# A change to a kernel

A Trainium2 kernel in Tile for eight cores. Each change is traced through the code before it is run; then its result is given, and at the end why.

## The inputs

From the reference program:

~~~python
D_MODEL = 1024
BATCH = 1
SEQ = 1024
DEPTH = 1
HEAD_DIM = 64
N_HEADS = D_MODEL // HEAD_DIM
N_HEADS_SB = N_HEADS // 2
N_HEADS_DIL = N_HEADS - N_HEADS_SB
D_SB = N_HEADS_SB * HEAD_DIM
D_DIL = N_HEADS_DIL * HEAD_DIM
D_IN = 3 * D_SB + 3 * D_DIL
D_FF = 2816
DILATED_PATTERNS = ((128, 1), (512, 4), (2048, 16))
BLOCK = 128
ROPE_THETA = 10000.0
RMS_EPS = 1e-6
HALF_STEP = 0.5
kernel_name = 'hybrid_stickbreak_dilated_macaron'
_drawn_inputs = setup_float32
def setup_float32(seed: int = 0) -> dict:
    key = jax.random.key(0)
    ks = jax.random.split(key, 16)
    def normal(k, shape, scale):
        return jax.random.normal(k, shape, jnp.float32) * scale
    def gain(k, shape):
        return 1.0 + 0.02 * jax.random.normal(k, shape, jnp.float32)
    dm, df = D_MODEL ** -0.5, D_FF ** -0.5
    return {
        'x': normal(ks[0], (BATCH, SEQ, D_MODEL), 1.0),
        'ffn1_norm': gain(ks[1], (DEPTH, D_MODEL)),
        'ffn1_w_gate': normal(ks[2], (DEPTH, D_MODEL, D_FF), dm),
        'ffn1_w_up': normal(ks[3], (DEPTH, D_MODEL, D_FF), dm),
        'ffn1_w_down': normal(ks[4], (DEPTH, D_FF, D_MODEL), df),
        'mix_norm': gain(ks[5], (DEPTH, D_MODEL)),
        'w_in': normal(ks[6], (DEPTH, D_MODEL, D_IN), dm),
        'sb_out_norm': gain(ks[7], (DEPTH, D_SB)),
        'dil_out_norm': gain(ks[8], (DEPTH, D_DIL)),
        'w_out': normal(ks[9], (DEPTH, D_MODEL, D_MODEL), dm),
        'ffn2_norm': gain(ks[10], (DEPTH, D_MODEL)),
        'ffn2_w_gate': normal(ks[11], (DEPTH, D_MODEL, D_FF), dm),
        'ffn2_w_up': normal(ks[12], (DEPTH, D_MODEL, D_FF), dm),
        'ffn2_w_down': normal(ks[13], (DEPTH, D_FF, D_MODEL), df),
        'final_norm': gain(ks[14], (D_MODEL,)),
    }
def setup_float32(seed=0):
    import zlib
    import numpy as np
    out = dict(_drawn_inputs(seed))
    spreads = {}
    factors = {'ffn1_norm': 5.052,
     'sb_out_norm': 5.703,
     'dil_out_norm': 5.956,
     'ffn2_norm': 8.0,
     'final_norm': 2.873}
    for name, (base, spread) in spreads.items():
        noise = np.random.default_rng([zlib.crc32(name.encode()), seed]).standard_normal(out[name].shape)
        drawn = base * np.exp(spread * noise) if base else spread * noise
        out[name] = jnp.asarray(drawn.astype(out[name].dtype))
    for name, factor in factors.items():
        out[name] = (out[name] * factor).astype(out[name].dtype)
    return out
def setup_inputs():
    return {k: jnp.asarray(v).astype(jnp.bfloat16) for k, v in setup_float32(0).items()}
~~~

## The kernel

This version passes the check below.

~~~python
import numpy as np
import ml_dtypes
import concourse.bass as bass
import concourse.tile as tile
from concourse import mybir
from concourse.libnrt import (
    PhysicalAddress,
    get_dma_mask_from_physical,
    logical_to_physical_core_id,
)
BF = mybir.dt.bfloat16
FP = mybir.dt.float16
F32 = mybir.dt.float32
I32 = mybir.dt.int32
ALU = mybir.AluOpType
ACT = mybir.ActivationFunctionType
AX = mybir.AxisListType
ENG = mybir.EngineType
GROUPS = [list(range(8))]
D, S, EPS = 1024, 1024, 1e-6
NK = 8
NM = 11
def input_shard_spec():
    return {
        "ffn1_w_gate": (None, None, "hbm"),
        "ffn1_w_up": (None, None, "hbm"),
        "ffn1_w_down": (None, "hbm", None),
        "ffn2_w_gate": (None, None, "hbm"),
        "ffn2_w_up": (None, None, "hbm"),
        "ffn2_w_down": (None, "hbm", None),
    }
def _tables():
    half = 32
    inv = 10000.0 ** (-np.arange(half, dtype=np.float64) / half)
    ang = np.arange(S, dtype=np.float64)[None, :] * inv[:, None]
    cos = np.concatenate([np.cos(ang)] * 2, 0)
    sin = np.concatenate([np.sin(ang)] * 2, 0)
    one = np.ones((64, S))
    cos = np.concatenate([one, cos], 0)
    sin = np.concatenate([0.0 * one, sin], 0)
    ql = np.arange(128)[:, None]
    u = np.arange(S)[None, :]
    d = 896 + ql - u
    c = ((d >= 0) & (d <= 128)).astype(int)
    c = c + ((d >= 0) & (d <= 512) & (d % 4 == 0)) + ((d >= 0) & (d % 16 == 0))
    lnc = np.where(c > 0, 8.0 * np.log(np.maximum(c, 1)), -1e30).astype(np.float32)
    kp = np.arange(128)[:, None]
    kk = np.arange(128)[None, :]
    fold = (kp % 64 == kk % 64).astype(np.float32) / 1024
    tri = -(kp >= kk).astype(np.float16)
    ones = -np.ones((128, 128), np.float16)
    big = (1024.0 * np.eye(128)).astype(np.float16)
    neg = np.where(kp >= kk, -60000.0, 0.0).astype(np.float16)
    perm = np.zeros((128, 128), np.float32)
    for a in range(32):
        perm[64 + a + 32, 64 + a] = -1.0
        perm[64 + a, 64 + a + 32] = 1.0
    blk = np.zeros((128, 128), np.float32)
    blk[:64, 0] = 1.0 / 512
    blk[64:, 1] = 1.0 / 512
    ident = np.eye(128, dtype=np.float32)
    h = np.concatenate([tri, ones, big, neg], 1)
    b = np.concatenate([ident, perm, blk], 1).astype(ml_dtypes.bfloat16)
    cs = np.concatenate([cos, sin], 1).astype(ml_dtypes.bfloat16)
    return h, b, cs, lnc, fold
def _route(arm, to_rank):
    rank = arm.logical % 8
    dst = logical_to_physical_core_id(arm.logical - rank + to_rank(rank), arm.node_id_4)
    mask = get_dma_mask_from_physical(int(arm) % 128, dst)
    return PhysicalAddress.from_phys(dst, node_id=arm.node_id_4), rank, mask
class Flag:
    def __init__(self):
        self.t = None
class Order:
    LAT = {"PE": 0.3, "ACT": 0.2, "DVE": 0.15, "POOL": 0.1}
    AGAIN = {"PE": 0.0, "ACT": 0.1, "DVE": 0.07, "POOL": 0.0}
    def __init__(self, slots):
        self.free = dict.fromkeys(self.LAT, 0.0)
        self.slots = {k: [0.0] * n for k, n in slots.items()}
        self.turn = dict.fromkeys(slots, 0)
        self.held = {k: [] for k in slots}
        self.tasks = []
        self.table = None
        self.now = 0.0
        self.cur = None
        self.mode = "F"
    @staticmethod
    def _mode(q):
        return q[3] if len(q) > 3 else "F"
    def spawn(self, gen, prio=5, at=None):
        t = {"g": gen, "r": self.now if at is None else at, "p": prio, "q": None, "end": 0.0}
        t["same"], t["eng"] = t["r"], None
        self.tasks.append(t)
        self._advance(t)
    def _advance(self, t):
        prev, self.cur = self.cur, t
        try:
            t["q"] = next(t["g"])
        except StopIteration:
            self.tasks.remove(t)
        self.cur = prev
    def set(self, flag, delay=0.0):
        flag.t = self.cur["r"] + delay
    def rel(self, tag):
        k = self.held[tag].pop(0)
        self.slots[tag][k] = self.cur["end"]
    def run(self):
        while self.tasks:
            moved = True
            while moved:
                moved = False
                for t in list(self.tasks):
                    if t not in self.tasks:
                        continue
                    q = t["q"]
                    if q[0] == "wait" and q[1].t is not None:
                        t["r"] = max(t["r"], q[1].t)
                        t["same"] = max(t["same"], q[1].t)
                        self._advance(t)
                        moved = True
            best = None
            for t in self.tasks:
                q = t["q"]
                if q[0] == "op":
                    st = max(t["same"] if q[1] == t["eng"] else t["r"], self.free[q[1]])
                    if q[1] == "ACT" and len(q) > 3 and q[3] != self.table:
                        st += 1.3
                elif q[0] == "acq":
                    k = self.turn[q[1]]
                    if self.slots[q[1]][k] is None:
                        continue
                    st = max(t["r"], self.slots[q[1]][k])
                else:
                    continue
                late = 0.12 * t["p"]
                if q[0] == "op" and q[1] == "PE" and self._mode(q) != self.mode:
                    late += 0.4
                key = (st + late, t["p"])
                if best is None or key < best[0]:
                    best = (key, st, t)
            assert best is not None, [t["q"] for t in self.tasks]
            _, st, t = best
            q = t["q"]
            if q[0] == "acq":
                k = self.turn[q[1]]
                self.slots_free = self.slots[q[1]][k]
                self.turn[q[1]] = (k + 1) % len(self.slots[q[1]])
                self.slots[q[1]][k] = None
                self.held[q[1]].append(k)
                t["r"] = max(t["r"], st)
                t["same"] = max(t["same"], self.slots_free)
            else:
                self.now = st
                e = st + q[2]
                self.free[q[1]] = e
                if q[1] == "PE":
                    if self._mode(q) != self.mode:
                        self.mode = self._mode(q)
                        self.free[q[1]] = e = e + 0.11
                elif len(q) > 3:
                    self.table = q[3]
                t["end"] = e
                t["r"] = e + self.LAT[q[1]]
                t["eng"], t["same"] = q[1], e + self.AGAIN[q[1]]
            self._advance(t)
def kernel(tc: tile.TileContext, ins: dict, outs: list) -> None:
    nc = tc.nc
    with (
        tc.sbuf_pool(name="const", bufs=1) as cp,
        tc.sbuf_pool(name="wts", bufs=1) as wp,
        tc.sbuf_pool(name="act", bufs=1) as ap,
        tc.psum_pool(name="ps", bufs=1) as ps,
    ):
        sh = {}
        for h in range(2):
            sh["rx1", h] = ap.tile([128, 512], BF, name=f"rx1_{h}")
            sh["rx3", h] = ap.tile([128, 512], BF, name=f"rx3_{h}")
            sh["xall", h] = ap.tile([128, 8, NK, 64], BF, name=f"xall_{h}")
            sh["oall", h] = ap.tile([128, 8, 64], BF, name=f"oall_{h}")
            sh["xa", h] = ap.tile([128, 2, NK, 64], BF, name=f"xa_{h}")
        with tc.collective(
            replica_groups=GROUPS, shared_outs=[t[:] for t in sh.values()], sems=12
        ) as cc:
            with tc.manual_schedule(
                engines={ENG.PE, ENG.Activation, ENG.DVE, ENG.Pool}
            ):
                _body(nc, tc, cc, ins, outs[0], cp, wp, ap, ps, sh)
def _body(nc, tc, cc, ins, out, cp, wp, ap, ps, sh):
    th, tb, tcs, tln, tfo = _tables()
    th_d = nc.inline_tensor(th, name="tab_h")
    tb_d = nc.inline_tensor(tb, name="tab_b")
    tcs_d = nc.inline_tensor(tcs, name="tab_cs")
    tln_d = nc.inline_tensor(tln, name="tab_ln")
    tfo_d = nc.inline_tensor(tfo, name="tab_fo")
    names = [(n, h) for n in ("rx1", "ag", "a2a", "x2", "rx3", "y") for h in range(2)]
    sem = dict(zip(names, cc.sems))
    pid = nc.sync.partition_id()
    oth = nc.s_assert_within(pid + 1 - (pid % 2) * 2, 0, 7)
    def hold(d, after):
        tc.add_manual_dep(
            d.ins, after.ins.name,
            mybir.DependencyInfo(mybir.DependencyClass.Sync, mybir.DependencyReason.DATA),
            reason="prefetch behind the exchange",
        )
    class Ffn:
        def __init__(self, pre):
            self.wg = wp.tile([128, NK, NM * 128], BF, name="wg", tag="wg")
            self.wu = wp.tile([128, NK, NM * 128], BF, name="wu", tag="wu")
            self.wd = wp.tile([128, NM, D], BF, name="wd", tag="wd")
            sg = ins[pre + "_w_gate"][0].rearrange("(k p) f -> p k f", p=128)
            su = ins[pre + "_w_up"][0].rearrange("(k p) f -> p k f", p=128)
            sd = ins[pre + "_w_down"][0].rearrange("(m p) d -> p m d", p=128)
            self.src = {"g": (self.wg, sg), "u": (self.wu, su), "d": (self.wd, sd)}
        def load(self, which, a, b, k0=0, k1=NK, eng=nc.sync):
            t, s = self.src[which]
            if which == "d":
                return eng.dma_start(out=t[:, a:b, :], in_=s[:, a:b, :])
            c = slice(a * 128, b * 128)
            return eng.dma_start(out=t[:, k0:k1, c], in_=s[:, k0:k1, c])
    xin = ins["x"][0]
    early = tc.sbuf_pool(name="early", bufs=1)
    pools = [early.__enter__()]
    xt = [pools[-1].tile([128, D], BF, name=f"xt{h}") for h in range(2)]
    def load_x(h):
        nc.sync.dma_start(out=xt[h][0:64, :], in_=xin[bass.ds(pid * 64 + h * 512, 64), :])
        nc.sync.dma_start(out=xt[h][64:128, :], in_=xin[bass.ds(oth * 64 + h * 512, 64), :])
    warm = cp.tile([128, 512], BF, name="warm")
    nc.vector.memset(warm[:], 0.0)
    dummy = cp.tile([128, 1], F32, name="dummy")
    nc.scalar.activation(dummy[:], warm[:, 0:1], ACT.Sqrt)
    f1 = Ffn("ffn1")
    load_x(0)
    tabb = cp.tile([128, 384], BF, name="tabb")
    nc.scalar.dma_start(out=tabb[:], in_=tb_d[:, :])
    ident, perm, blk = tabb[:, 0:128], tabb[:, 128:256], tabb[:, 256:258]
    graw1 = cp.tile([8, 128], BF, name="graw1")
    nc.scalar.dma_start(out=graw1[:], in_=ins["ffn1_norm"][0, :].rearrange("(k p) -> k p", p=128))
    f1.load("g", 0, 2, 0, 4, nc.scalar)
    load_x(1)
    f1.load("g", 0, 2, 4, 8)
    f1.load("u", 0, 2)
    f1.load("g", 2, 4)
    f1.load("u", 2, 4)
    graw = cp.tile([8, 128], BF, name="graw")
    for nm, c0 in (("sb_out_norm", 0), ("dil_out_norm", 64)):
        nc.sync.dma_start(
            out=graw[:, c0 : c0 + 64], in_=ins[nm][0, :].rearrange("(k p) -> k p", p=64)
        )
    for a, b in ((4, 6), (6, 8), (8, 11)):
        f1.load("g", a, b)
        f1.load("u", a, b)
    for a, b in ((0, 4), (4, 8), (8, 11)):
        f1.load("d", a, b)
    xp = []
    for h in range(2):
        t = ap.tile([128, 512], BF, name=f"xp{h}")
        for c in range(2):
            nc.sync.dma_start(
                out=t[64 * c : 64 * c + 64, :],
                in_=xin[bass.ds(pid * 64 + h * 512, 64), c * 512 : c * 512 + 512],
            )
        xp.append(t)
    wide = {}
    def wide_gain(nm, src):
        t = cp.tile([128, 512], BF, name="g_" + nm)
        for c in range(2):
            nc.sync.dma_start(
                out=t[64 * c : 64 * c + 64, :],
                in_=src[c * 512 : c * 512 + 512].unsqueeze(0).to_broadcast([64, 512]),
            )
        wide[nm] = t
    wide_gain("mix", ins["mix_norm"][0])
    fold = cp.tile([128, 128], F32, name="fold")
    nc.sync.dma_start(out=fold[:], in_=tfo_d[:, :])
    win = cp.tile([128, NK, 384], BF, name="win")
    win_src = ins["w_in"][0].rearrange("(k p) f -> p k f", p=128)
    for slot, grp in enumerate((0, 3, 1, 4, 2, 5)):
        nc.sync.dma_start(
            out=win[:, :, slot * 64 : slot * 64 + 64],
            in_=win_src[:, :, bass.ds(pid * 64 + grp * 512, 64)],
        )
    gain = cp.tile([128, 16], F32, name="gain")
    epst = cp.tile([128, 1], F32, name="epst")
    nc.gpsimd.memset(epst[:], EPS)
    nhalf = cp.tile([128, 1], F32, name="nhalf")
    nc.gpsimd.memset(nhalf[:], -0.5)
    qscale = cp.tile([128, 1], F32, name="qscale")
    nc.gpsimd.memset(qscale[0:64, :], 0.125)
    nc.gpsimd.memset(qscale[64:128, :], 1.0)
    first_half = (-7, 2)
    SLOTS = dict(g=2, u=2, c=2, o=1, e=1)
    od = Order(SLOTS | dict(w=4, p=2, pT=2))
    def pst(shape, dtype, name, tag):
        return ps.tile(shape, dtype, name=name, tag=tag, bufs=SLOTS[tag])
    def wt(shape, dtype, name, bufs=1):
        return ap.tile(shape, dtype, name=name, tag=name, bufs=bufs)
    def lt(shape, dtype, name, bufs=1):
        return pools[-1].tile(shape, dtype, name=name, tag=name, bufs=bufs)
    def flags(*names):
        return {(n, h): Flag() for n in names for h in range(2)}
    fl = flags(
        "xT", "hT", "hT2", "rx1", "own1", "xall", "q", "k", "v", "sps", "oall", "xa", "rx3", "own3"
    )
    def op(e, us, table=None):
        return ("op", e, us) if table is None else ("op", e, us, table)
    def wait(f):
        return ("wait", f)
    def acq(tag):
        return ("acq", tag)
    def act(cols):
        return 0.06 + cols * 0.00084
    def rstd(ss, n, name, tag=None):
        y = wt(list(ss.shape), F32, "y" + name)
        v = wt(list(ss.shape), F32, "v" + name)
        yield op("DVE", 0.07)
        nc.vector.tensor_scalar(v[:], ss, EPS, None, op0=ALU.add)
        yield op("POOL", 0.35 + 0.16 * ss.shape[1])
        nc.gpsimd.tensor_tensor(
            y[:], v[:], nhalf[:].to_broadcast(list(ss.shape)), op=ALU.pow
        )
        if tag:
            od.rel(tag)
        return y
    def rstd_act(ss, n, name, tag=None):
        y = wt(list(ss.shape), F32, "y" + name)
        yield op("ACT", 0.2, "sqrt")
        nc.scalar.activation(y[:], ss, ACT.Sqrt, scale=1.0 if tag else 1.0 / n, bias=epst[:])
        if tag:
            od.rel(tag)
        yield op("DVE", 0.07)
        nc.vector.reciprocal(y[:], y[:])
        return y
    def gate_up(f, rhs, hT, a, b, fast, tags, done, prio):
        c = b - a
        yield acq(tags[0])
        pg = pst([128, 4, 128], F32, "pg", tags[0])
        yield acq(tags[1])
        pu = pst([128, 4, 128], F32, "pu", tags[1])
        mid = Flag()
        for w, p in ((f.wg, pg), (f.wu, pu)):
            for m in range(c):
                yield op("PE", 0.53)
                for k in range(NK):
                    nc.tensor.matmul(
                        p[:, m, :], w[:, k, (a + m) * 128 : (a + m + 1) * 128], rhs(k),
                        start=(k == 0), stop=(k == NK - 1),
                    )
            if p is pg:
                od.set(mid)
        full = Flag()
        od.set(full)
        def evict():
            sg = wt([128, 4, 128], F32, "sg", bufs=2)
            yield wait(mid)
            if fast:
                yield op("ACT", act(c * 128), "silu")
                nc.scalar.activation(sg[:, :c, :], pg[:, :c, :], ACT.Silu)
                od.rel(tags[0])
                yield wait(full)
                yield op("DVE", 0.07 + c * 0.1)
                nc.vector.tensor_tensor(hT[:, a:b, :], sg[:, :c, :], pu[:, :c, :], op=ALU.mult)
                od.rel(tags[1])
            else:
                yield op("ACT", act(c * 128), "exp")
                nc.scalar.activation(sg[:, :c, :], pg[:, :c, :], ACT.Tanh, scale=0.5)
                yield op("DVE", 0.07 + c * 0.133)
                nc.vector.scalar_tensor_tensor(
                    sg[:, :c, :], sg[:, :c, :], 1.0, pg[:, :c, :], op0=ALU.add, op1=ALU.mult
                )
                od.rel(tags[0])
                yield wait(full)
                yield op("DVE", 0.07 + c * 0.133)
                nc.vector.tensor_tensor(hT[:, a:b, :], sg[:, :c, :], pu[:, :c, :], op=ALU.mult)
                od.rel(tags[1])
            if done is not None:
                od.set(done)
        od.spawn(evict(), prio, at=mid.t)
    last_down = [None]
    def down(f, hT, own):
        t0 = 0 if own else 64
        yield acq("c")
        po = pst([128, 512], F32, "pdn", "c")
        for m in range(NM):
            yield op("PE", 0.268, "C")
            for c in range(2):
                last_down[0] = nc.tensor.matmul(
                    po[64 * c : 64 * c + 64, :], hT[:, m, t0 : t0 + 64],
                    f.wd[:, m, c * 512 : c * 512 + 512], start=(m == 0), stop=(m == NM - 1),
                )
        return po
    def to_peer(dst, src, sm):
        inc = None
        for arm in tc.SwitchCoreId([ENG.Pool], n=128):
            pa, rank, mask = _route(arm, lambda r: r ^ 1)
            cc.remote_dma(
                dst, src, remote_sem=sm, pid=pa.pnc, routing_id=pa.rid, dma_engine_mask=mask
            )
            inc = mask.bit_count()
        cc.wait_inc(sm, inc, acquire=[dst])
    def send_partner(po, rx, sm, factor, flag):
        tx = wt([128, 512], BF, "tx")
        yield op("ACT", act(512))
        nc.scalar.activation(tx[:], po[:], ACT.Copy, scale=factor)
        od.rel("c")
        yield op("POOL", 1.0)
        to_peer(rx[:], tx[:], sm)
        od.set(flag, 1.0)
    def norm_of(x, name, by_act=False):
        ss = wt([128, 1], F32, "ss" + name)
        junk = wt([128, 512], BF, "junk")
        yield op("ACT", act(512) + 0.1)
        nc.scalar.activation(junk[:], x[:], ACT.Square, accum_out=ss[:])
        yield acq("e")
        pf = pst([128, 1], F32, "pf", "e")
        yield op("PE", 0.15)
        nc.tensor.matmul(pf[:], fold[:], ss[:], start=True, stop=True)
        return (yield from (rstd_act if by_act else rstd)(pf[:], D, name, "e"))
    def transposed(x, r, dst, g):
        xn = []
        for b in range(2):
            cols = slice(256 * b, 256 * b + 256)
            xn.append(wt([128, 256], BF, f"xn{b}"))
            yield op("DVE", 0.33)
            nc.vector.scalar_tensor_tensor(
                xn[b][:], x[:, cols], r[:], g[:, cols], op0=ALU.mult, op1=ALU.mult
            )
        yield acq("e")
        pt = pst([128, 4, 128], BF, "ptx", "e")
        for b in range(2):
            yield op("PE", 0.13)
            for c in range(2):
                nc.tensor.transpose(
                    pt[:, 2 * b + c, :], xn[b][:, c * 128 : c * 128 + 128], ident
                )
        to = dst.rearrange("p (H c) t -> p c H t", H=2)
        src = pt[:].rearrange("p c (H t) -> p c H t", H=2)
        other = Flag()
        def second():
            yield op("DVE", 0.2)
            nc.vector.tensor_copy(to[:, 2:4], src[:, 2:4])
            od.set(other)
        od.spawn(second(), -8, at=od.cur["r"])
        yield op("ACT", act(256))
        nc.scalar.copy(to[:, 0:2], src[:, 0:2])
        yield wait(other)
        od.rel("e")
    pwm = pst([128, 512], F32, "pwm", "o")
    for i in range(22):
        nc.tensor.matmul(pwm[:], warm[:, 0:128], warm[:], start=True, stop=True)
    def gains_in(src, c0, n):
        yield acq("e")
        gp = pst([128, 32], BF, "gp", "e")
        yield op("PE", 0.1)
        nc.tensor.transpose(gp[:, :n], src[:], ident[:n, :n])
        yield op("DVE", 0.1)
        nc.vector.tensor_copy(gain[:, c0 : c0 + n], gp[:, :n])
        od.rel("e")
    xT = [lt([128, NK, 128], BF, f"xT{h}") for h in range(2)]
    def first_norm(h):
        ss = wt([128, 2], F32, f"ss0{h}")
        s1 = wt([128, 1], F32, f"s10{h}")
        junk = wt([128, 512], BF, "junk")
        junkv = lt([128, 512], BF, "junkv", bufs=2)
        sq = Flag()
        def on_act():
            yield op("ACT", act(512) + 0.1)
            nc.scalar.activation(junk[:], xt[h][:, 0:512], ACT.Square, accum_out=ss[:, 0:1])
            od.set(sq)
        od.spawn(on_act(), h)
        yield op("DVE", 0.6)
        nc.vector.scalar_tensor_tensor(
            junkv[:], xt[h][:, 512:], 1.0, xt[h][:, 512:], op0=ALU.mult, op1=ALU.mult,
            accum_out=ss[:, 1:2],
        )
        yield wait(sq)
        yield op("DVE", 0.07)
        nc.vector.tensor_tensor(s1[:], ss[:, 0:1], ss[:, 1:2], op=ALU.add)
        r = yield from rstd_act(s1[:], D, f"a{h}")
        xn = lt([128, D], BF, "xn0", bufs=2)
        def half(c, done):
            cols = slice(512 * c, 512 * c + 512)
            yield op("DVE", 0.27)
            nc.vector.tensor_scalar(xn[:, cols], xt[h][:, cols], r[:], None, op0=ALU.mult)
            yield acq("c")
            pt = pst([128, 4, 128], BF, "pt0", "c")
            yield op("PE", 0.27)
            for k in range(4):
                nc.tensor.transpose(
                    pt[:, k, :], xn[:, (4 * c + k) * 128 : (4 * c + k + 1) * 128], ident
                )
            if c == 0:
                yield op("DVE", 0.6)
                nc.vector.tensor_tensor(
                    xT[h][:, 0:4, :], pt[:],
                    gain[:, 0:4].unsqueeze(2).to_broadcast([128, 4, 128]), op=ALU.mult,
                )
            else:
                yield op("ACT", 1.0)
                for k in range(4):
                    nc.scalar.activation(
                        xT[h][:, 4 + k, :], pt[:, k, :], ACT.Copy, scale=gain[:, 4 + k : 5 + k]
                    )
            od.rel("c")
            od.set(done)
        od.spawn(half(1, fl["xT", h]), h, at=od.cur["r"])
        yield from half(0, Flag())
    hT = [wt([128, NM, 128], BF, f"hT{h}") for h in range(2)]
    xr = [wt([128, 512], F32, f"xr_{h}") for h in range(2)]
    xnT = [wt([128, NK, 64], BF, f"xnT{h}") for h in range(2)]
    def finish_residual(h, po, src, rx, fac):
        base = wt([128, 512], F32, "base")
        yield op("DVE", 0.6)
        nc.vector.tensor_tensor(base[:], src[:], rx[:], op=ALU.add)
        yield op("DVE", 0.6)
        nc.vector.scalar_tensor_tensor(
            xr[h][:], po[:], fac, base[:], op0=ALU.mult, op1=ALU.add
        )
        od.rel("c")
    def first_chain(h, po):
        yield wait(fl["rx1", h])
        yield from finish_residual(h, po, xp[h], sh["rx1", h], 0.5)
        r = yield from norm_of(xr[h], f"m{h}")
        yield from transposed(xr[h], r, xnT[h][:], wide["mix"])
        yield op("POOL", 4.0)
        cc.remote_dma_broadcast_einops(
            sh["xall", h][:], xnT[h][:], remote_sem=sem["ag", h], repeat="R p k t -> S p R k t"
        )
        cc.wait_inc(sem["ag", h], 16, acquire=[sh["xall", h][:]])
        od.set(fl["xall", h], 1.0)
    late = {}
    def late_tables():
        tabh = cp.tile([128, 512], FP, name="tabh")
        ds = [nc.sync.dma_start(out=tabh[:], in_=th_d[:, :])]
        cs = cp.tile([128, 2 * S], BF, name="cs")
        ds.append(nc.sync.dma_start(out=cs[:], in_=tcs_d[:, :]))
        lnc = cp.tile([128, S], F32, name="lnc")
        ds.append(nc.sync.dma_start(out=lnc[:], in_=tln_d[:, :]))
        for d in ds:
            hold(d, last_down[0])
        late.update(tabh=tabh, cs=cs, lnc=lnc)
    def ffn1():
        def G(h, a, b, done=None):
            yield from gate_up(
                f1, lambda k: xT[h][:, k, :], hT[h], a, b, True, "gu", done, 4
            )
        def D(h):
            po = yield from down(f1, hT[h], False)
            od.spawn(send_partner(po, sh["rx1", h], sem["rx1", h], 0.5, fl["rx1", h]), -10,
                     at=od.cur["r"])
            po = yield from down(f1, hT[h], True)
            od.set(fl["own1", h])
            od.spawn(first_chain(h, po), -10, at=od.cur["r"])
        yield wait(fl["xT", 0])
        yield from G(0, 0, 2)
        yield wait(fl["xT", 1])
        yield from G(1, 0, 2)
        yield from G(0, 2, 4)
        yield from G(1, 2, 4)
        yield from G(0, 4, 8)
        yield from G(1, 4, 8)
        yield from G(0, 8, 11, fl["hT", 0])
        yield wait(fl["hT", 0])
        yield from D(0)
        late_tables()
        yield from G(1, 8, 11, fl["hT", 1])
        yield wait(fl["hT", 1])
        yield from D(1)
    f2 = None
    qT, kT, v, raw = [], [], [], {}
    mixer = tc.sbuf_pool(name="mixer", bufs=1)
    def open_mixer():
        early.__exit__(None, None, None)
        pools.append(mixer.__enter__())
        qT.extend(lt([128, 512], BF, f"qT{h}") for h in range(2))
        kT.append(lt([128, S], BF, "kT"))
        v.append(lt([128, 8, 128], BF, "v"))
    todo = []
    def prefetch_start():
        nonlocal f2
        f2 = Ffn("ffn2")
        wout = cp.tile([128, NK, D], BF, name="wout")
        wo = ins["w_out"][0].rearrange("(h r p) d -> r h p d", h=2, p=64)
        late["wout"] = wout
        cuts = ((0, 2), (2, 4), (4, 6), (6, 8), (8, 11))
        todo.extend((q,) for q in range(8))
        todo.extend((w, a, b, k, k + 4) for a, b in cuts for w in "gu" for k in (0, 4))
        todo.extend(("d", a, a + 1) for a in range(NM))
        late["wo"] = wo
    def prefetch(n, after):
        after = [after] * 3
        for _ in range(min(n, len(todo))):
            piece = todo.pop(0)
            if len(piece) > 1:
                d = f2.load(*piece)
            else:
                d = nc.sync.dma_start(
                    out=late["wout"][:, piece[0], :], in_=late["wo"][piece[0]]
                )
            hold(d, after[0])
            after = after[1:] + [d]
    def load_fgain():
        wide_gain("final", ins["final_norm"])
    scaled = Flag()
    def scale_wout():
        for q in range(8):
            w = late["wout"][:, q, :]
            if q % 2:
                yield op("DVE", 0.36)
                nc.vector.tensor_scalar(w, w, gain[:, 8 + q : 9 + q], None, op0=ALU.mult)
            else:
                yield op("ACT", act(1024))
                nc.scalar.activation(w, w, ACT.Copy, scale=gain[:, 8 + q : 9 + q])
        od.set(scaled)
    def rope(h, which, p):
        r_ = lt([128, 512], BF, "raw", bufs=2)
        yield op("ACT", act(512))
        nc.scalar.activation(
            r_[:], p[:], ACT.Copy, scale=qscale[:] if which == 0 else 1.0
        )
        od.rel("c")
        dst = qT[h][:] if which == 0 else kT[0][:, h * 512 : h * 512 + 512]
        yield acq("c")
        p = pst([128, 512], F32, "prp", "c")
        yield op("PE", 0.27)
        nc.tensor.matmul(p[:], perm, r_[:], start=True, stop=True)
        t1 = lt([128, 512], BF, "t1")
        t2 = lt([128, 512], BF, "t2")
        cs = late["cs"]
        yield op("DVE", 0.34)
        nc.vector.tensor_tensor(t1[:], r_[:], cs[:, h * 512 : h * 512 + 512], op=ALU.mult)
        yield op("DVE", 0.6)
        nc.vector.tensor_tensor(
            t2[:], p[:], cs[:, S + h * 512 : S + h * 512 + 512], op=ALU.mult
        )
        od.rel("c")
        yield op("DVE", 0.34)
        nc.vector.tensor_tensor(dst, t1[:], t2[:], op=ALU.add)
        od.set(fl["qk"[which], h])
    def v_rows(h, p):
        vT = lt([128, 512], BF, "vT", bufs=2)
        yield op("ACT", act(512))
        nc.scalar.activation(vT[:], p[:], ACT.Copy)
        od.rel("c")
        yield acq("e")
        pt = pst([128, 4, 128], BF, "pvt", "e")
        yield op("PE", 0.27)
        for t in range(4):
            nc.tensor.transpose(pt[:, t, :], vT[:, t * 128 : t * 128 + 128], ident)
        yield op("DVE", 0.34)
        nc.vector.tensor_copy(v[0][:, 4 * h : 4 * h + 4, :], pt[:])
        od.rel("e")
        od.set(fl["v", h])
    def qkv(h):
        yield wait(fl["xall", h])
        yield wait(fl["own1", 1])
        for which in range(3):
            yield acq("c")
            if h == 0 and which == 0:
                open_mixer()
            p = pst([128, 512], F32, "pqk", "c")
            first = None
            for k in range(NK):
                yield op("PE", 0.263)
                mm = nc.tensor.matmul(
                    p[:], win[:, k, 128 * which : 128 * which + 128], sh["xall", h][:, :, k, :],
                    start=(k == 0), stop=(k == NK - 1),
                )
                first = first or mm
            if which == 0:
                if h == 0:
                    prefetch_start()
                    prefetch(8, first)
                    wide_gain("ffn2", ins["ffn2_norm"][0])
                    prefetch(2, first)
                    od.spawn(scale_wout(), 0, at=od.cur["r"] + 5)
                else:
                    prefetch(len(todo), first)
                    load_fgain()
            od.spawn(rope(h, which, p) if which < 2 else v_rows(h, p), first_half[h], at=od.cur["r"])
    def sb_z(h, i):
        o = max(0, 128 * i - 512 * h)
        pz = pst([128, 512], F32, "pz", "u")
        nc.tensor.matmul(
            pz[:, o:], kT[0][0:64, 128 * i : 128 * i + 128], qT[h][0:64, o:],
            start=True, stop=True,
        )
        return pz, o
    def sb_mask(h, i, pz, o):
        if i >= 4 * h:
            nc.tensor.matmul(
                pz[:, o : o + 128], late["tabh"][:, 256:384], late["tabh"][:, 384:512],
                start=False, stop=False, skip_group_check=True,
            )
    sp, run, zms, pTs, ws = {}, {}, {}, {}, {}
    fr = {(h, i): Flag() for h in range(2) for i in range(8)}
    fs = {(h, i): Flag() for h in range(2) for i in range(8)}
    fw = {(h, i): Flag() for h in range(2) for i in range(8)}
    used = {i: Flag() for i in range(4)}
    read = {j: Flag() for j in range(4)}
    fz = [Flag() for _ in range(8)]
    fp = [Flag() for _ in range(8)]
    def softplus(h, i, pz, o):
        t = lt([128, 512], FP, f"sp{i}")
        sp[h, i] = t
        yield op("ACT", act(512 - o), "sp")
        nc.scalar.activation(t[:, o:], pz[:, o:], ACT.Softplus)
        od.rel("u")
        od.set(fs[h, i])
        if i == 0:
            od.set(fl["sps", h])
    def runs(h):
        last = 4 * h + 3
        od.set(fr[h, last])
        for i in range(last - 1, -1, -1):
            yield wait(fs[h, i + 1])
            on = max(0, 128 * (i + 1) - 512 * h)
            if i == last - 1:
                run[h, i] = (sp[h, last], on)
                od.set(fr[h, i])
                continue
            if h == 1 and i < 4:
                yield wait(used[i])
            rt = lt([128, 512], FP, f"run{i}")
            prev, po_ = run[h, i + 1]
            yield op("DVE", 0.07 + (512 - po_) * 0.00052)
            nc.vector.tensor_tensor(
                rt[:, po_:], sp[h, i + 1][:, po_:], prev[:, po_:], op=ALU.add
            )
            if on < po_:
                yield op("DVE", 0.1)
                nc.vector.tensor_copy(rt[:, on:po_], sp[h, i + 1][:, on:po_])
            run[h, i] = (rt, on)
            od.set(fr[h, i])
    def dl_max(h, j, piece, pd, c0, c1):
        if piece == 0:
            zms[j] = (
                lt([128, 128 * (j % 4 + 5)], F32, f"zm{j % 4}"),
                lt([128, 2], F32, f"m{j % 4}"),
                lt([128, 1], F32, f"mm{j % 4}"),
            )
        zm, m, mm = zms[j]
        l0 = (7 - j) * 128
        yield op("DVE", 0.07 + (c1 - c0) * 0.00104)
        nc.vector.tensor_tensor_reduce(
            zm[:, c0:c1], pd[:, : c1 - c0], late["lnc"][:, l0 + c0 : l0 + c1],
            1.0, -3.0e38, ALU.add, ALU.max, m[:, piece : piece + 1],
        )
        od.rel("g")
        if c1 == 128 * (j + 1):
            if piece == 1:
                yield op("DVE", 0.07)
                nc.vector.tensor_tensor(m[:, 0:1], m[:, 0:1], m[:, 1:2], op=ALU.max)
            yield op("DVE", 0.07)
            nc.vector.tensor_scalar(mm[:], m[:, 0:1], -0.125, None, op0=ALU.mult)
            od.set(fz[j])
    def scores(h):
        yield wait(fl["q", h])
        yield wait(fl["k", h])
        od.spawn(runs(h), first_half[h] - 1, at=od.cur["r"])
        last = 4 * h + 3
        for s in range(last + 1):
            i = last - s
            j, piece = (s, 0) if h == 0 else (4 + s // 2, s % 2)
            if h == 1 and i < 4:
                yield wait(used[i])
            if h == 1 and piece == 0:
                yield wait(read[j - 4])
            yield acq("u")
            yield acq("g")
            c0, c1 = 512 * piece, min(128 * (j + 1), 512 * piece + 512)
            w = 512 - max(0, 128 * i - 512 * h)
            yield op("PE", max(w, c1 - c0) * 0.00052, "R")
            pz, o = sb_z(h, i)
            pd = pst([128, 512], F32, "pd", "g")
            q0 = 128 * j - 512 * h
            nc.tensor.matmul(
                pd[:, : c1 - c0], qT[h][64:128, q0 : q0 + 128], kT[0][64:128, c0:c1],
                start=True, stop=True,
            )
            sb_mask(h, i, pz, o)
            od.spawn(softplus(h, i, pz, o), first_half[h] - 1, at=od.cur["r"])
            od.spawn(dl_max(h, j, piece, pd, c0, c1), first_half[h] - 1, at=od.cur["r"])
        for j in range(4 * h, 4 * h + 4):
            od.spawn(dl_row(h, j), first_half[h])
        od.spawn(sb_rows(h), first_half[h])
        od.spawn(values(h), first_half[h])
    def dl_row(h, j):
        yield wait(fl["sps", h])
        yield wait(fz[j])
        yield acq("p")
        n = 128 * (j + 1)
        zm, _, mm = zms[j]
        p = lt([128, S], BF, "p", bufs=2)
        den = lt([128, 1], F32, "den", bufs=4)
        yield op("ACT", act(n) + 0.2, "exp")
        nc.scalar.activation(
            p[:, :n], zm[:, :n], ACT.Exp, bias=mm[:], scale=0.125, accum_out=den[:]
        )
        if h == 0:
            od.set(read[j])
        yield op("DVE", 0.07)
        nc.vector.reciprocal(den[:], den[:])
        yield op("DVE", 0.07 + n * 0.0003)
        nc.vector.tensor_scalar(p[:, :n], p[:, :n], den[:], None, op0=ALU.mult)
        yield acq("c")
        pt = pst([128, 8, 128], BF, "ptd", "c")
        yield op("PE", 0.066 * (j + 1) + 0.05)
        for i in range(j + 1):
            nc.tensor.transpose(pt[:, i, :], p[:, i * 128 : i * 128 + 128], ident)
        od.rel("p")
        yield acq("pT")
        pT = lt([128, 8, 128], BF, "pT", bufs=2)
        yield op("DVE", 0.07 + n * 0.00052)
        nc.vector.tensor_copy(pT[:, : j + 1, :], pt[:, : j + 1, :])
        od.rel("c")
        pTs[j] = pT
        od.set(fp[j])
    def sb_rows(h):
        yield wait(fl["sps", h])
        for i in range(4 * h + 4):
            yield wait(fr[h, i])
            yield acq("w")
            yield acq("u")
            o = max(0, 128 * i - 512 * h)
            yield op("PE", (512 - o) * 0.00155 + 0.11, "R")
            pz, o = sb_z(h, i)
            sb_mask(h, i, pz, o)
            nc.tensor.matmul(
                pz[:, o:], late["tabh"][:, 0:128], sp[h, i][:, o:], start=False, stop=False,
                skip_group_check=True,
            )
            if (h, i) in run:
                rt, on = run[h, i]
                nc.tensor.matmul(
                    pz[:, on:], late["tabh"][:, 128:256], rt[:, on:], start=False, stop=False,
                    skip_group_check=True,
                )
            if h == 0:
                od.set(used[i])
            od.spawn(sb_exp(h, i, pz, o), first_half[h] - 1, at=od.cur["r"])
            if i >= 3:
                yield wait(fw[h, i - 3])
    def sb_exp(h, i, pz, o):
        w = lt([128, 512], BF, "w", bufs=4)
        yield op("ACT", act(512 - o), "exp")
        nc.scalar.activation(w[:, o:], pz[:, o:], ACT.Exp)
        od.rel("u")
        ws[h, i] = (w, o)
        od.set(fw[h, i])
    def values(h):
        yield wait(fl["v", h])
        yield acq("o")
        po = pst([128, 512], F32, "po", "o")
        n = 1 + h
        for s in range(4):
            sb = range(n * s, n * s + n)
            j = 4 * h + s
            for i in sb:
                yield wait(fw[h, i])
            yield wait(fp[j])
            a, b = [], []
            for i in sb:
                w, o = ws[h, i]
                a.append((po[0:64, o:], v[0][:, i, 0:64], w[:, o:], i == 0, i == 0, i > 0))
            q0 = 128 * s
            for i in range(j + 1):
                b.append(
                    (po[64:128, q0 : q0 + 128], v[0][:, i, 64:128], pTs[j][:, i, :],
                     i == 0, i == j, False)
                )
            yield op("PE", max(0.27 * n, 0.066 * (j + 1)), "C")
            while a or b:
                for x, c in ((a, 1), (b, 4)):
                    for _ in range(c):
                        if x:
                            o_, l_, r_, s_, e_, c_ = x.pop(0)
                            nc.tensor.matmul(o_, l_, r_, start=s_, stop=e_, skip_group_check=c_)
            for _ in sb:
                od.rel("w")
            od.rel("pT")
        oT = lt([128, 512], BF, "oT")
        other = Flag()
        def second():
            yield op("DVE", 0.34)
            nc.vector.tensor_copy(oT[:, 256:], po[:, 256:])
            od.set(other)
        od.spawn(second(), 0, at=od.cur["r"])
        yield op("ACT", act(256))
        nc.scalar.activation(oT[:, 0:256], po[:, 0:256], ACT.Copy)
        yield wait(other)
        od.rel("o")
        yield op("POOL", 1.2)
        cc.remote_dma_broadcast_einops(
            sh["oall", h][:], oT[:].rearrange("p (s t) -> p s t", s=8),
            remote_sem=sem["a2a", h], rearrange="R p S t -> S p R t",
        )
        cc.wait_inc(sem["a2a", h], 16, acquire=[sh["oall", h][:]])
        od.set(fl["oall", h], 1.2)
    def out_proj(h):
        yield wait(fl["oall", h])
        oall, xa = sh["oall", h], sh["xa", h]
        sq = wt([128, 8, 64], BF, "sq")
        rs = {}
        ready = Flag()
        def scales():
            yield op("DVE", 0.34)
            nc.vector.tensor_tensor(sq[:], oall[:], oall[:], op=ALU.mult)
            yield acq("c")
            pss = pst([128, 2], F32, "pss", "c")
            yield op("PE", 0.3, "C")
            for q in range(8):
                for c in range(2):
                    nc.tensor.matmul(
                        pss[64 * c : 64 * c + 64, :], sq[:, q, :], blk, start=(q == 0),
                        stop=(q == 7),
                    )
            rs["y"] = yield from rstd(pss[:], 512, "o", "c")
            od.set(ready)
        od.spawn(scales(), -16, at=od.cur["r"])
        yield wait(scaled)
        yield acq("e")
        yield acq("o")
        pw = (pst([128, 512], F32, "pwe", "e"), pst([128, 512], F32, "pwo", "o"))
        for q in range(8):
            yield op("PE", 0.268, "Q")
            for b in range(2):
                rows = slice(64 * b, 64 * b + 64)
                for c in range(2):
                    nc.tensor.matmul(
                        pw[b][64 * c : 64 * c + 64, :], oall[rows, q, :],
                        late["wout"][rows, q, c * 512 : c * 512 + 512], start=(q == 0),
                        stop=(q == 7),
                    )
        yield wait(ready)
        for b in range(2):
            yield op("DVE", 0.6)
            nc.vector.scalar_tensor_tensor(
                xr[h][:], pw[b][:], rs["y"][:, b : b + 1], xr[h][:], op0=ALU.mult, op1=ALU.add
            )
            od.rel("eo"[b])
        r = yield from norm_of(xr[h], "f")
        yield from transposed(xr[h], r, xa[:, 0], wide["ffn2"])
        yield op("POOL", 1.0)
        to_peer(xa[:, 1], xa[:, 0], sem["x2", h])
        od.set(fl["xa", h], 1.0)
    yalls = [sh["xall", h][:].rearrange("p r k t -> p r (k t)") for h in range(2)]
    yo = [wt([128, 512], BF, f"yo{h}") for h in range(2)]
    def to_first(h):
        yall = yalls[h]
        sm = sem["y", h]
        for arm in tc.SwitchCoreId([ENG.Pool], n=128):
            pa, rank, mask = _route(arm, lambda r: 0)
            cc.remote_dma(
                yall[:, rank, :], yo[h][:], remote_sem=sm, pid=pa.pnc, routing_id=pa.rid,
                dma_engine_mask=mask,
            )
            if rank == 0:
                base = arm.logical
                total = sum(
                    get_dma_mask_from_physical(
                        logical_to_physical_core_id(base + q, arm.node_id_4), int(arm) % 128
                    ).bit_count()
                    for q in range(8)
                )
                cc.wait_inc(sm, total, acquire=[yall[:, :, :]])
    def final(h, po):
        yield wait(fl["rx3", h])
        yield from finish_residual(h, po, xr[h], sh["rx3", h], 0.25)
        r = yield from norm_of(xr[h], "y", h == 1)
        yield op("DVE", 0.6)
        nc.vector.scalar_tensor_tensor(
            yo[h][:], xr[h][:], r[:], wide["final"][:], op0=ALU.mult, op1=ALU.mult
        )
        yield op("POOL", 1.2)
        to_first(h)
        for c in range(2):
            if h == 1 and c == 1:
                yield op("ACT", 0.1)
            (nc.sync, nc.scalar if h == 1 else nc.sync)[c].dma_start(
                out=out[0, h * 512 : h * 512 + 512, c * 512 : c * 512 + 512].rearrange(
                    "(r t) f -> t r f", t=64
                ),
                in_=yalls[h][64 * c : 64 * c + 64, :, :],
            )
    def ffn2():
        tags = {0: "gg", 1: "gu"}
        for h in range(2):
            yield wait(fl["xa", h])
            for a, b in ((0, 4), (4, 8), (8, 11)):
                yield from gate_up(
                    f2, lambda k: sh["xa", h][:, :, k, :], hT[h], a, b, False, tags[h],
                    fl["hT2", h] if b == NM else None, 4,
                )
            if h == 1:
                yield op("ACT", 0.05, "sqrt")
                nc.scalar.activation(dummy[:], epst[:], ACT.Sqrt)
            yield wait(fl["hT2", h])
            po = yield from down(f2, hT[h], False)
            od.spawn(send_partner(po, sh["rx3", h], sem["rx3", h], 0.25, fl["rx3", h]), 0,
                     at=od.cur["r"])
            po = yield from down(f2, hT[h], True)
            od.spawn(final(h, po), 0, at=od.cur["r"])
    od.table = "sqrt"
    od.free.update(PE=7.0, ACT=4.0, DVE=2.0)
    od.spawn(gains_in(graw1, 0, 8), 0, at=4.0)
    od.spawn(gains_in(graw, 8, 8), 0, at=22.0)
    od.spawn(first_norm(0), 0, at=5.1)
    od.spawn(first_norm(1), 1, at=6.3)
    od.spawn(ffn1(), 4)
    for h in range(2):
        od.spawn(qkv(h), first_half[h] + 1)
        od.spawn(scores(h), first_half[h])
        od.spawn(out_proj(h), -9)
    od.spawn(ffn2(), 6)
    od.run()
    mixer.__exit__(None, None, None)
~~~

## The check

Each version is built for the chip and then run in the instruction-level simulator with its race detector on. The run must end, and the outputs must be finite and agree with the reference within bounds. A version can fail by a data race, a semaphore race, a deadlock, NaN or inf, wrong values, a read of memory that it has not written, or a refusal by the build. The simulator fills memory that was never written with NaN and refuses most reads of bytes that still belong to an earlier tile. Tile gives a tile its slot at its first write; tiles of one tag take their slots in the order in which the code first writes them, while other ready work may be reordered; a deadlock over slots is found when the kernel is built. The race detector takes semaphore waits and drains, with what follows from them, as order. Queue order serves between TensorE's matmuls and transposes, except in the row-tile case below; on another engine it does not order a compute instruction's write after an earlier compute instruction's read, whatever the distance. It also counts as data races, when nothing orders them, two engines on one PSUM bank and 32-partition quadrant, reads included; two matmuls from different row tiles of one tiling mode into one bank and quadrant; and two Pool instructions in which different Q7 cores both read or both write the same 16 partitions, the cores being counted from each operand's start partition. A wait on an engine's compute instruction covers its earlier compute instructions. Most reads of SBUF or PSUM bytes last written under another tensor's name are refused, padding included.

## Change 1, to the kernel above

~~~diff
--- before.py
+++ after.py
@@ -73,6 +73,7 @@
         self.t = None
 class Order:
     LAT = {"PE": 0.3, "ACT": 0.2, "DVE": 0.15, "POOL": 0.1}
+    WINDOW = 0.3
     AGAIN = {"PE": 0.0, "ACT": 0.1, "DVE": 0.07, "POOL": 0.0}
     def __init__(self, slots):
         self.free = dict.fromkeys(self.LAT, 0.0)
@@ -118,13 +119,16 @@
                         t["same"] = max(t["same"], q[1].t)
                         self._advance(t)
                         moved = True
-            best = None
+            ready = []
             for t in self.tasks:
                 q = t["q"]
+                rank = t["p"]
                 if q[0] == "op":
                     st = max(t["same"] if q[1] == t["eng"] else t["r"], self.free[q[1]])
                     if q[1] == "ACT" and len(q) > 3 and q[3] != self.table:
                         st += 1.3
+                    if q[1] == "PE" and self._mode(q) != self.mode:
+                        rank += 3
                 elif q[0] == "acq":
                     k = self.turn[q[1]]
                     if self.slots[q[1]][k] is None:
@@ -132,14 +136,13 @@
                     st = max(t["r"], self.slots[q[1]][k])
                 else:
                     continue
-                late = 0.12 * t["p"]
-                if q[0] == "op" and q[1] == "PE" and self._mode(q) != self.mode:
-                    late += 0.4
-                key = (st + late, t["p"])
-                if best is None or key < best[0]:
-                    best = (key, st, t)
-            assert best is not None, [t["q"] for t in self.tasks]
-            _, st, t = best
+                ready.append((st, rank, t, q[1]))
+            assert ready, [t["q"] for t in self.tasks]
+            first = min(ready, key=lambda c: c[0])
+            st, _, t, _ = min(
+                (c for c in ready if c[3] == first[3] and c[0] <= first[0] + self.WINDOW),
+                key=lambda c: (c[1], c[0]),
+            )
             q = t["q"]
             if q[0] == "acq":
                 k = self.turn[q[1]]
@@ -289,7 +292,7 @@
     nc.gpsimd.memset(qscale[64:128, :], 1.0)
     first_half = (-7, 2)
     SLOTS = dict(g=2, u=2, c=2, o=1, e=1)
-    od = Order(SLOTS | dict(w=4, p=2, pT=2))
+    od = Order(SLOTS | dict(w=4, p=2, pT=2, t=1, raw=3))
     def pst(shape, dtype, name, tag):
         return ps.tile(shape, dtype, name=name, tag=tag, bufs=SLOTS[tag])
     def wt(shape, dtype, name, bufs=1):
@@ -600,6 +603,9 @@
             after = after[1:] + [d]
     def load_fgain():
         wide_gain("final", ins["final_norm"])
+    def preload():
+        yield op("ACT", 0.1, "sp")
+        nc.scalar.activation(dummy[:], epst[:], ACT.Softplus)
     scaled = Flag()
     def scale_wout():
         for q in range(8):
@@ -612,7 +618,8 @@
                 nc.scalar.activation(w, w, ACT.Copy, scale=gain[:, 8 + q : 9 + q])
         od.set(scaled)
     def rope(h, which, p):
-        r_ = lt([128, 512], BF, "raw", bufs=2)
+        yield acq("raw")
+        r_ = lt([128, 512], BF, "raw", bufs=3)
         yield op("ACT", act(512))
         nc.scalar.activation(
             r_[:], p[:], ACT.Copy, scale=qscale[:] if which == 0 else 1.0
@@ -623,11 +630,13 @@
         p = pst([128, 512], F32, "prp", "c")
         yield op("PE", 0.27)
         nc.tensor.matmul(p[:], perm, r_[:], start=True, stop=True)
+        yield acq("t")
         t1 = lt([128, 512], BF, "t1")
         t2 = lt([128, 512], BF, "t2")
         cs = late["cs"]
         yield op("DVE", 0.34)
         nc.vector.tensor_tensor(t1[:], r_[:], cs[:, h * 512 : h * 512 + 512], op=ALU.mult)
+        od.rel("raw")
         yield op("DVE", 0.6)
         nc.vector.tensor_tensor(
             t2[:], p[:], cs[:, S + h * 512 : S + h * 512 + 512], op=ALU.mult
@@ -635,6 +644,7 @@
         od.rel("c")
         yield op("DVE", 0.34)
         nc.vector.tensor_tensor(dst, t1[:], t2[:], op=ALU.add)
+        od.rel("t")
         od.set(fl["qk"[which], h])
     def v_rows(h, p):
         vT = lt([128, 512], BF, "vT", bufs=2)
@@ -668,6 +678,7 @@
                 first = first or mm
             if which == 0:
                 if h == 0:
+                    od.spawn(preload(), 9, at=od.cur["r"])
                     prefetch_start()
                     prefetch(8, first)
                     wide_gain("ffn2", ins["ffn2_norm"][0])
@@ -944,7 +955,7 @@
         to_peer(xa[:, 1], xa[:, 0], sem["x2", h])
         od.set(fl["xa", h], 1.0)
     yalls = [sh["xall", h][:].rearrange("p r k t -> p r (k t)") for h in range(2)]
-    yo = [wt([128, 512], BF, f"yo{h}") for h in range(2)]
+    yo = xp
     def to_first(h):
         yall = yalls[h]
         sm = sem["y", h]
~~~

### Trace

1. The hunks, in order.
   - `WINDOW = 0.3`: a constant of the build-time list scheduler `Order`.
   - `run`: the score `st + 0.12*p` (plus 0.4 for a PE mode change) gives way to a choice on one resource. Among candidates within 0.3 of the earliest, the lowest `(rank, st)` wins, and a PE mode change adds 3 to rank. This alters emission order on PE, ACT, DVE and Pool.
   - `Order(SLOTS | dict(..., t=1, raw=3))`: two new bookkeeping tags; no PSUM bank is added.
   - `preload`: a Softplus on ACT from `epst` into `dummy`.
   - `rope`: `raw` goes from 2 to 3 buffers, with `acq("raw")`, `acq("t")` and their releases.
   - `qkv`: spawns `preload` at h=0, which=0, priority 9.
   - `yo = xp`: the output staging now reuses the `xp0`/`xp1` tiles.

2. Selection code. `ready` holds `(st, rank, t, q[1])`; `q[1]` is an engine name for ops and a tag for acquisitions. The sets {PE, ACT, DVE, POOL} and {g,u,c,o,e,w,p,pT,t,raw} do not overlap, so no op is compared with an acquisition. The key is `(c[1], c[0])`, so task dicts are never compared, and ties go to list order. An acquisition with a `None` slot is skipped, as before. The chosen `st` may be up to 0.3 late. The code is sound Python.

3. Can the new order emit a reader before its writer? The weakest place is `first_norm`: `fl["xT", h]` is set only by `half(1, ...)`, while `half(0, Flag())` writes `xT[h][:, 0:4, :]`. Trace for h=0:
   - DVE 5.1–5.7, ACT square 5.1 to about 5.69, add at 5.89, sqrt at 6.11, reciprocal 6.51–6.58.
   - `first_norm(1)` wants DVE at 6.3, but the reciprocal at 6.51 has rank 0 against 1 and wins.
   - `half(0)` continues on DVE with `same` = 6.65. `half(1)` is spawned at r = 6.73 with equal rank, so half 0 goes 6.65–6.92 and half 1 6.92–7.19.
   - Half 0's transposes run about 7.1–7.37 and half 1's to 7.64.
   - Half 0's DVE multiply is ready near 7.67, half 1's ACT at 7.94.
   The first gate matmul can start only after the ACT end, past 9. The multiply that writes columns 0–3 is emitted well before that.

4. Is `gain` written before those multiplies? `gains_in(graw1)` has PE at 7.0, with equal rank and a lower `st` than half 0's 7.07, so it goes first. Its DVE copy is at 7.4. `first_norm(1)` at 7.19 is within 0.3 of it but has rank 1, so the copy wins. It precedes the multiply at 7.67. For h=1 both halves again share rank, and half 0 leads on `st`.

5. `dl_max` for h=1: `m[:, 0:1]` is written by piece 0 and combined by piece 1. `zms[j]` is set when piece 0 is spawned. Both pieces share rank; piece 0 has the earlier `r` and stands earlier in the list, so it is chosen first. `od.set(fz[j])` comes only on the piece with `c1 == 128 * (j + 1)`.

6. `rope` buffers: can a writer wait for a reader that sits behind it? Four ropes exist (q0, k0, q1, k1). `r_` is written by ACT after `acq("raw")`; its readers are the `perm` matmul and the `t1` multiply, and `od.rel("raw")` follows the multiply. The matmul was emitted earlier in the same generator. `t1` and `t2` have one buffer each; `acq("t")` precedes both writes and `od.rel("t")` follows the add that reads them. So no second rope can put its `t1` write between the first's `t1` write and its add on DVE.

7. Can the new acquisitions form a cycle with `c` (2 slots)? A rope holding `t` already owns its `prp` bank and needs only DVE, so `t` always drains. A rope waiting for `raw` holds its `pqk` bank, but that needs three raws out: q0, k0 and q1 all unfinished when k1 is done. `qkv(1)` needs `xall[1]`, whose chain runs residual, norm, transposes and a 4.0 broadcast after `own1`, against a few units for q0 and k0. Releases pop the oldest held entry, perhaps another task's, but the number of live tiles still never exceeds the buffers.

8. Single-buffer tiles without an acquisition, under the new order:
   - `sg` (2): a third ACT write needs a third `pu`, so an earlier multiply is already emitted.
   - `base`, `tx`: h=0 and h=1 uses lie a whole FFN stretch apart.
   - `vT` has two uses for two buffers; `den` (4) is bounded by `p` (2).
   - `sp{i}`, `run{i}` wait on `used[i]`; `zm{j%4}` waits on `read[j - 4]`.
   - `xn{b}`: if both `out_proj` run close together, h=0's transposes wait for `e`, freed when h=1's `rstd` Pool op ends at T. They are emitted at T and T+0.13, while h=1's first `xn` write is at T+0.1 and its second near T+0.43. Each follows its reader.

9. A cycle through `o`, `c` and `pT`: rows 6 and 7 hold both `c`, waiting for `pT`; `values(1)` waits for `o`; `out_proj(0)` holds `o` and waits for `ready`, whose `scales` needs `c`. `values(1)` asks for `o` when it is spawned with the rows, before any row has run exp and transposes. If `out_proj(0)` took `o` first, `scales` at priority -16 asks for `c` after one 0.34 DVE op and outranks the rows. The full timing cannot be simulated on paper, so this stays the residual risk, but it is not reached on the traced order.

10. `yo = xp`. Each tile is [128, 512] BF, the shape and dtype of the old `yo`. `xp[h]` is written by the sync DMA and read once, by `finish_residual` in `first_chain`. `final` writes `yo[h]` in full on DVE before `to_first` sends it. The bytes stay under one name, and the old read precedes the write through the whole mixer, with Tile tracking both accesses. The tag `"yo"` that `rstd(..., "o", ...)` makes is separate from `xp0`/`xp1`.

11. Space: `raw` gains 1024 bytes per partition, and the two removed `yo` tiles free 2048. PSUM stays at 2+2+2+1+1 = 8 banks, the count the Trainium skill gives.

12. `preload`: `epst` is filled by a Pool memset at the start, and `dummy` is written only by ACT and read by nobody. Softplus is already used in this kernel. A late or early turn costs only an activation table switch.

13. Early pool exit and prefetch: `open_mixer` and `prefetch_start` still stand behind `wait(fl["own1", 1])`, after every `f1` and `xT` reader is emitted. Every core emits the same Pool order, so sends and waits pair as before.

14. Weighing: no fault was followed to a failure. The riskiest new access is the `t1`/`t2` reuse under the reordered DVE queue, closed by `yield acq("t")` with `od.rel("t")` after the add. The `xp` reuse is closed by the single earlier read. The forecast is a pass, with a build-time slot deadlock as the main alternative.

Verdict before the run: it passes the check (chance of passing: 83 in 100).

### Result

The version passed the check.

## Why change 1 passed

A near version deadlocked:

~~~text
concourse.bass_interp.DeadlockException: Deadlock detected!
Tile t1_1162 (needed by I-1168, InstTensorTensor from kernel.py::636) is waiting for a slot of tag 't1' (without tag= or offset=, a tile's tag is its name) of pool 'mixer' (bufs=1); all of that tag's slots are held by t1_1139.
If the tiles on a line above must be live at the same time, raise bufs= for their tag or give some of them another tag.
Core 0, ins I-1170, InstTensorTensor from kernel.py::643 deadlocked waiting for instruction I-1168, InstTensorTensor from kernel.py::636 to start in instruction I-1170
[cut]
~~~

From that version to this one:

~~~diff
--- before.py
+++ after.py
@@ -293,5 +293,5 @@
     first_half = (-7, 2)
     SLOTS = dict(g=2, u=2, c=2, o=1, e=1)
-    od = Order(SLOTS | dict(w=4, p=2, pT=2))
+    od = Order(SLOTS | dict(w=4, p=2, pT=2, t=1, raw=3))
     def pst(shape, dtype, name, tag):
         return ps.tile(shape, dtype, name=name, tag=tag, bufs=SLOTS[tag])
@@ -619,5 +619,6 @@
         od.set(scaled)
     def rope(h, which, p):
-        r_ = lt([128, 512], BF, "raw", bufs=2)
+        yield acq("raw")
+        r_ = lt([128, 512], BF, "raw", bufs=3)
         yield op("ACT", act(512))
         nc.scalar.activation(
@@ -630,4 +631,5 @@
         yield op("PE", 0.27)
         nc.tensor.matmul(p[:], perm, r_[:], start=True, stop=True)
+        yield acq("t")
         t1 = lt([128, 512], BF, "t1")
         t2 = lt([128, 512], BF, "t2")
@@ -635,4 +637,5 @@
         yield op("DVE", 0.34)
         nc.vector.tensor_tensor(t1[:], r_[:], cs[:, h * 512 : h * 512 + 512], op=ALU.mult)
+        od.rel("raw")
         yield op("DVE", 0.6)
         nc.vector.tensor_tensor(
@@ -642,4 +645,5 @@
         yield op("DVE", 0.34)
         nc.vector.tensor_tensor(dst, t1[:], t2[:], op=ALU.add)
+        od.rel("t")
         od.set(fl["qk"[which], h])
     def v_rows(h, p):
@@ -952,5 +956,5 @@
         od.set(fl["xa", h], 1.0)
     yalls = [sh["xall", h][:].rearrange("p r k t -> p r (k t)") for h in range(2)]
-    yo = [wt([128, 512], BF, f"yo{h}") for h in range(2)]
+    yo = xp
     def to_first(h):
         yall = yalls[h]
~~~

The weakest place is `rope`. `t1` and `t2` have one buffer each, and DVE runs in emitted order. Tile cannot give a second `t1` a slot until the first one's reader, the add into `dst`, is done.

With equal rank, `key=lambda c: (c[1], c[0])` picks the smaller start time. A rope that has just used DVE is offered 0.07 later (`AGAIN`), so another ready rope can slip in between its multiply and its add.

The near version shows this. I-1168 (the `t1` multiply of `t1_1162`) waits for the slot of `t1_1139`, and I-1170 waits for I-1168. The printed lines place I-1170 at the add, very likely the one that reads `t1_1139`, so each waits for the other.

This version adds `t=1` and `yield acq("t")` before `t1` is made, and `od.rel("t")` after the add. The scheduler therefore cannot emit a second `t1` write before the first add. The rule that one tag's slots bind comes from the message; the fix comes from the code.

The passing kernel has the same single `t1` without these lines. Only its emission order kept the ropes apart there.

`yo = xp` is safe because `xp[h]` has one early reader, `finish_residual` in `first_chain`, before `final` overwrites it.

On a chip. No chip run of this version is shown, and a pass in the simulator leaves that open.

The trace in hindsight. The forecast was right. Step 6 decided it.

Step 2: "no op is compared with an acquisition" is too broad: `first` compares the start times of all candidates, and only the choice by rank is kept to one resource.

Step 3: "ACT square 5.1 to about 5.69" is false. `on_act` is spawned while `now` is 0, so it runs 4.0–4.59. The add is then at 5.77 (not 5.89), the reciprocal at 6.39–6.46, the halves at 6.53–6.80 and 6.80–7.07.

Step 4: "half 0's 7.07" is 7.0, a tie won by list order. "the copy wins" is false: `first_norm(1)` starts at 7.07, and 7.4 lies 0.33 later. The copy goes at 7.67, tied with the multiply and ahead by list order; the multiply follows at 7.77.

Step 9: "asks for `o` when it is spawned" is false; `values` first waits on `fl["v", h]`. The pass settles its open `o`/`c`/`pT` cycle. Step 8's `xn` times were estimates, and its "a whole FFN stretch apart" overstates `ffn1`, where only `late_tables()` and `G(1, 8, 11)` are emitted by that generator between `D(0)` and `D(1)`.

To carry over. When a build-time scheduler's selection rule changes, check each single-buffer tile shared by concurrent generators for an acquire before its first write and a release after its last reader. Timing alone may have kept them apart before.
